# A change to a kernel

A Trainium2 kernel in Tile. Each change is traced through the code before it is run; then its result is given, and at the end why.

## The inputs

From the reference program:

~~~python
D_MODEL = 2048
BATCH = 1
SEQ = 256
DEPTH = 2
GRID_W = 64
HEAD_DIM = 128
NA_HEADS = 4
NA_WIN_ROWS = 8
NA_WIN_COLS = 16
MLA_HEADS = 6
MLA_Q_RANK = 512
MLA_KV_RANK = 256
MLA_NOPE = 128
MLA_ROPE = 64
MLA_V = 128
MLA_Q_BLOCK = 128
ROPE_THETA = 10000.0
SWA_HEADS = 6
SWA_KV_HEADS = 2
SWA_WINDOW = 128
SWA_BLOCK = 128
D_A = NA_HEADS * HEAD_DIM
D_B = MLA_HEADS * MLA_V
D_C = SWA_HEADS * HEAD_DIM
D_MIX = D_A + D_B + D_C
IN_A = 3 * D_A
IN_B = MLA_Q_RANK + MLA_KV_RANK + MLA_ROPE
IN_C = (SWA_HEADS + 2 * SWA_KV_HEADS) * HEAD_DIM
D_IN = IN_A + IN_B + IN_C
D_FF = -(-8 * D_MODEL // (3 * 256)) * 256
DEEPNORM_ALPHA = (2 * DEPTH) ** 0.25
DEEPNORM_BETA = (8 * DEPTH) ** -0.25
LN_EPS = 1e-5
RMS_EPS = 1e-6
NEG_INF = -1e30
kernel_name = "hybrid_parallel_heads_encoder"
_drawn_inputs = setup_inputs
def setup_inputs(seed: int = 0) -> dict:
    key = jax.random.key(seed)
    ks = jax.random.split(key, 20)
    L, D = DEPTH, D_MODEL
    nrm = jax.random.normal
    beta = DEEPNORM_BETA
    col_scale = np.ones((D_IN,), dtype=np.float32)
    col_scale[2 * D_A:3 * D_A] = beta
    v_c0 = IN_A + IN_B + (SWA_HEADS + SWA_KV_HEADS) * HEAD_DIM
    col_scale[v_c0:v_c0 + SWA_KV_HEADS * HEAD_DIM] = beta
    ukv_scale = np.ones((MLA_HEADS, MLA_NOPE + MLA_V), dtype=np.float32)
    ukv_scale[:, MLA_NOPE:] = beta
    ukv_scale = ukv_scale.reshape(-1)
    return {
        "x": nrm(ks[0], (BATCH, SEQ, D), jnp.float32),
        "c": nrm(ks[1], (BATCH, D), jnp.float32),
        "w_ada": nrm(ks[2], (L, D, 6 * D), jnp.float32) * (0.1 * D ** -0.5),
        "b_ada": nrm(ks[3], (L, 6 * D), jnp.float32) * 0.01,
        "w_in": nrm(ks[4], (L, D, D_IN), jnp.float32) * (D ** -0.5) * jnp.asarray(col_scale),
        "na_rpb": nrm(ks[5], (L, NA_HEADS, 2 * NA_WIN_ROWS - 1, 2 * NA_WIN_COLS - 1), jnp.float32) * 0.1,
        "mla_q_norm": 1.0 + 0.02 * nrm(ks[6], (L, MLA_Q_RANK), jnp.float32),
        "mla_kv_norm": 1.0 + 0.02 * nrm(ks[7], (L, MLA_KV_RANK), jnp.float32),
        "mla_w_uq": nrm(ks[8], (L, MLA_Q_RANK, MLA_HEADS * (MLA_NOPE + MLA_ROPE)), jnp.float32) * (MLA_Q_RANK ** -0.5),
        "mla_w_ukv": nrm(ks[9], (L, MLA_KV_RANK, MLA_HEADS * (MLA_NOPE + MLA_V)), jnp.float32) * (MLA_KV_RANK ** -0.5) * jnp.asarray(ukv_scale),
        "swa_sink": nrm(ks[10], (L, SWA_HEADS), jnp.float32) * 0.5,
        "out_norm_g": 1.0 + 0.02 * nrm(ks[11], (L, D_MIX), jnp.float32),
        "w_o": nrm(ks[12], (L, D_MIX, D), jnp.float32) * (D_MIX ** -0.5) * beta,
        "ln1_g": 1.0 + 0.02 * nrm(ks[13], (L, D), jnp.float32),
        "ln1_b": 0.02 * nrm(ks[14], (L, D), jnp.float32),
        "w_gu": nrm(ks[15], (L, D, 2 * D_FF), jnp.float32) * (D ** -0.5),
        "w_down": nrm(ks[16], (L, D_FF, D), jnp.float32) * (D_FF ** -0.5) * beta,
        "ln2_g": 1.0 + 0.02 * nrm(ks[17], (L, D), jnp.float32),
        "ln2_b": 0.02 * nrm(ks[18], (L, D), jnp.float32),
    }
def setup_inputs(seed=0):
    import zlib
    import numpy as np
    out = dict(_drawn_inputs(seed))
    spreads = {}
    factors = {'na_rpb': 3.061,
     'mla_q_norm': 8.0,
     'mla_kv_norm': 6.67,
     'swa_sink': 8.0,
     'out_norm_g': 5.299}
    for name, (base, spread) in spreads.items():
        noise = np.random.default_rng([zlib.crc32(name.encode()), seed]).standard_normal(out[name].shape)
        drawn = base * np.exp(spread * noise) if base else spread * noise
        out[name] = __import__('jax').numpy.asarray(drawn.astype(out[name].dtype))
    for name, factor in factors.items():
        out[name] = (out[name] * factor).astype(out[name].dtype)
    return out
~~~

## The kernel

This version passes the check below.

~~~python
import math
from contextlib import ExitStack
import numpy as np
import concourse.bass as bass
import concourse.tile as tile
from concourse import mybir
from concourse._compat import with_exitstack
F32 = mybir.dt.float32
F32R = mybir.dt.float32r
AF = mybir.ActivationFunctionType
ALU = mybir.AluOpType
AX = mybir.AxisListType
PSUM = bass.MemoryType.PSUM
P = 128
D = 2048
S = 256
L = 2
KT = D // P
GRID_W = 64
WIN_COLS = 16
A_HEADS = 4
B_HEADS = 6
C_HEADS = 6
C_KV = 2
ROPE = 64
D_FF = 5632
NFF = D_FF // P
FFG = 4
GSZ = NFF // FFG
ALPHA = (2 * L) ** 0.25
LN_EPS = 1e-5
RMS_EPS = 1e-6
BIG = 1e30
SC_AC = 128 ** -0.5
SC_B = 192 ** -0.5
NVEC = 96 + 64 + 4 + 2 + 16
HK = KT // 2
HB, KO = 6, 12
KS, NS = 11, 12
EARLY = (22, 20, 21, 16, 17, 18, 19, 14, 15)
def _stream0():
    seq = [(n, k) for k in range(HK) for n in range(8)]
    for j in range(HK):
        seq += [(EARLY[j], k) for k in range(HK)]
        seq += [(n, HK + j) for n in range(4)]
    for n in EARLY[HK:]:
        seq += [(n, k) for k in range(HK)]
    for n in (4, 5, 6, 7) + EARLY:
        seq += [(n, k) for k in range(HK, KT)]
    for n in range(8, 14):
        seq += [(n, k) for k in range(KT)]
    return seq
def _stream_gu0():
    seq = [(n, k) for k in range(KS) for n in range(HB)]
    for n in range(HB, NS):
        seq += [(n, k) for k in range(KS)]
    for n in range(NS):
        seq += [(n, k) for k in range(KS, KT)]
    return seq
def _stream_head():
    return [(n, k) for k in range(KO) for n in range(HB)] + [(n, k) for n in range(HB) for k in range(KO, KT)]
def _pieces(t, seq):
    ns, ks = np.array(seq).T
    b = t.reshape(-1, P, KT, P)[ns, :, ks]
    return b.reshape(-1, KT, P, P).transpose(0, 2, 1, 3).reshape(-1, P, KT * P)
T2K, T1K, RAWB, HIB = 28, 24, 4, 4
DEFER = 8
RATE = ((0.19, 0.135, 0.135), (0.04, 0.05, 0.05))
NPOOL = 4
V_ADA, V_LN1G, V_LN1B, V_LN2G, V_LN2B = 0, 96, 112, 128, 144
V_QN, V_KVN, V_GN = 160, 164, 166
C_ID, C_FOLD, C_CS, C_MASK, C_ONES, C_DIST = 0, 128, 256, 512, 576, 704
NCONST = 1088
SLOPES = [float(np.float32(2.0 ** (-8.0 * (i + 1) / C_HEADS))) for i in range(C_HEADS)]
@with_exitstack
def tile_encoder(ctx: ExitStack, tc: tile.TileContext, xT, cB, w_ada, vecs, rpb, sink, consts,
                 w_in, w_va, w_vc, w_uq, w_ukv, w_o, w_gu, w_dn, out):
    nc = tc.nc
    pe, ve, ac, po, sy = nc.tensor, nc.vector, nc.scalar, nc.gpsimd, nc.sync
    cst = ctx.enter_context(tc.tile_pool(name="cst", bufs=1))
    wp = ctx.enter_context(tc.tile_pool(name="wp", bufs=1))
    sb = ctx.enter_context(tc.tile_pool(name="sb", bufs=1))
    ps = ctx.enter_context(tc.tile_pool(name="ps", bufs=1, space=PSUM))
    def t2k(name):
        return sb.tile([P, 512], F32, tag="t2k", bufs=T2K, name=name)
    def t2kr(name):
        return sb.tile([P, 512], F32R, tag="t2k", bufs=T2K, name=name)
    def t1k(name):
        return sb.tile([P, S], F32, tag="t1k", bufs=T1K, name=name)
    def tmp(name, tag="tmp", bufs=6):
        return sb.tile([P, S], F32, tag=tag, bufs=bufs, name=name)
    def small(name, n=2):
        return sb.tile([P, n], F32, tag="small", bufs=24, name=name)
    def pg(name):
        return ps.tile([P, 512], F32, tag="g", bufs=4, name=name)
    def pa(tag, bufs, name):
        return ps.tile([P, 512], F32, tag=tag, bufs=bufs, name=name)
    cs = cst.tile([P, NCONST], F32, name="cs")
    ident = cs[:, C_ID:C_ID + P]
    fold = cs[:, C_FOLD:C_FOLD + P]
    cossin = cs[:, C_CS:C_CS + S]
    maskc = cs[:, C_MASK:C_MASK + GRID_W]
    ones = cs[:, C_ONES:C_ONES + P]
    dist = cs[:, C_DIST:C_DIST + 384]
    cond = cst.tile([P, D], F32, name="cond")
    crow = wp.tile([P, D], F32, tag="raw", bufs=RAWB, name="crow")
    sy.dma_start(out=crow[:1], in_=cB)
    vec = cst.tile([P, L * NVEC], F32, name="vec")
    sy.dma_start(out=vec, in_=vecs)
    snk = cst.tile([P, L * C_HEADS], F32, name="snk")
    nsnk = cst.tile([P, L * C_HEADS], F32, name="nsnk")
    def late_constants():
        sy.dma_start(out=cs, in_=consts)
        sy.dma_start(out=snk, in_=sink)
        ve.tensor_scalar(out=nsnk, in0=snk, scalar1=-1.0, scalar2=None, op0=ALU.mult)
    one = tmp("one")
    ve.memset(one, 1.0)
    for i in range(0, D, 512):
        cb = pg(f"cond{i}")
        pe.matmul(cb[:], lhsT=one[:1, :P], rhs=crow[:1, i:i + 512], start=True, stop=True)
        ac.activation(out=cond[:, i:i + 512], in_=cb[:], func=AF.Silu)
    xspin = cst.tile([P, 512], F32R, name="xspin")
    ac.activation(out=xspin, in_=cond[:, :512], func=AF.Copy)
    eps_ln = cst.tile([P, 1], F32, name="eps_ln")
    ve.memset(eps_ln, LN_EPS / (ALPHA * ALPHA))
    warm = cst.tile([P, 1], F32, name="warm")
    eps_rms = cst.tile([P, 1], F32, name="eps_rms")
    ve.memset(eps_rms, RMS_EPS)
    ax = cst.tile([P, KT, S], F32, name="ax")
    def vcol(l, c, n=1):
        return vec[:, l * NVEC + c:l * NVEC + c + n]
    mods = {}
    for l in range(L):
        for part in range(6):
            mods[l, part] = cst.tile([P, KT], F32, name=f"mod{l}_{part}")
    gate = [None]
    last_mm = [None]
    ada_pending = ([(0, p, k) for k in range(KT) for p in (1, 0)]
                   + [(0, 2, k) for k in range(KT)]
                   + [(0, p, k) for k in range(KT) for p in (4, 3)]
                   + [(0, 5, k) for k in range(KT)]
                   + [(1, p, k) for p in (1, 0, 2, 4, 3, 5) for k in range(KT)])
    def ada_group(l, part):
        return 1 if l == 0 and part == 1 else 4 if l == 0 else KT
    def ada_finish(l, part, c0, n):
        m = mods[l, part][:, c0:c0 + n]
        if part in (2, 5):
            ve.tensor_scalar(out=m, in0=m, scalar1=1.0, scalar2=1.0 / ALPHA, op0=ALU.add, op1=ALU.mult)
        elif part in (1, 4):
            ac.activation(out=m, in_=m, func=AF.Copy, bias=1.0)
    def ada(n):
        for _ in range(n):
            if not ada_pending:
                return
            l, part, k = ada_pending.pop(0)
            w = wp.tile([P, D], F32, tag="raw", bufs=RAWB, name=f"ada{l}_{part}_{k}")
            sy.dma_start(out=w, in_=w_ada[l, part * KT + k])
            with after(gate[0]), tc.high_priority(100 if l == 0 and part < 2 else -1000):
                ve.tensor_tensor_reduce(out=w, in0=w, in1=cond, op0=ALU.mult, op1=ALU.add, scale=1.0,
                                        scalar=vcol(l, V_ADA + part * KT + k), accum_out=mods[l, part][:, k:k + 1])
            g = ada_group(l, part)
            if k % g == g - 1:
                ada_finish(l, part, k + 1 - g, g)
    credit = [0.0, 0.0]
    def need(l, part, k=KT - 1):
        g = ada_group(l, part)
        k += g - 1 - k % g
        while (l, part, k) in ada_pending:
            ada(1)
    def pace(us):
        credit[0] += credit[1] * us
        while credit[0] >= 1.0:
            credit[0] -= 1.0
            ada(1)
    uid = [0]
    def raw_ins(i):
        return i.ins if hasattr(i, "ins") else i
    def after(*ins):
        st = ExitStack()
        for i in ins:
            if i is not None:
                st.enter_context(tc.issue_after(i))
        return st
    def wload(src, cols, splits, gates=(), lo_eng=None):
        uid[0] += 1
        u = uid[0]
        pace(5.2 * cols / 2048)
        raw = wp.tile([P, 2048], F32, tag="raw", bufs=RAWB, name=f"raw{u}")
        sy.dma_start(out=raw[:, :cols], in_=src)
        res = []
        c0 = 0
        for i, n in enumerate(splits):
            hi = wp.tile([P, 1024], F32R, tag="hi", bufs=HIB, name=f"hi{u}_{i}")
            lo = wp.tile([P, 1024], F32R, tag="lo", bufs=HIB, name=f"lo{u}_{i}")
            eng = lo_eng[i] if lo_eng else ve
            with after(*gates):
                ac.activation(out=hi[:, :n], in_=raw[:, c0:c0 + n], func=AF.Copy)
                eng.tensor_tensor(out=lo[:, :n], in0=raw[:, c0:c0 + n], in1=hi[:, :n].bitcast(F32), op=ALU.subtract)
            res.append((c0, n, hi, lo))
            c0 += n
        def get(c, n):
            for s0, m, hi, lo in res:
                if s0 <= c and c + n <= s0 + m:
                    return hi[:, c - s0:c - s0 + n], lo[:, c - s0:c - s0 + n]
            raise AssertionError
        return get
    def gemm_t(acc, get, c0, X, kts):
        for i, k in enumerate(kts):
            h, lo = get(c0 + i * P, P)
            pe.matmul(acc[:], lhsT=h, rhs=X[k][:], start=(i == 0), stop=False)
            last_mm[0] = raw_ins(pe.matmul(acc[:, :S], lhsT=lo, rhs=X[k][:, :S], start=False,
                                           stop=(i == len(kts) - 1)))
    def gemm_last(acc, get, X, kts):
        ops = []
        for i, k in enumerate(kts):
            h, lo = get(i * P, P)
            ops += [(h, X[k][:, :S]), (h, X[k][:, S:]), (lo, X[k][:, :S])]
        for i, (w, x) in enumerate(ops):
            m_ = pe.matmul(acc[:, :S], lhsT=w, rhs=x, start=(i == 0), stop=(i == len(ops) - 1))
        last_mm[0] = raw_ins(m_)
    def gemm_one(acc, get, c0, X, kts):
        for i, k in enumerate(kts):
            h, lo = get(c0 + i * P, P)
            mm_one(acc, h, lo, X[k], i == 0, i == len(kts) - 1)
    def mm_one(acc, h, lo, x, first, end):
        pe.matmul(acc[:, :S], lhsT=h, rhs=x[:, :S], start=first, stop=False)
        pe.matmul(acc[:, :S], lhsT=h, rhs=x[:, S:], start=False, stop=False)
        last_mm[0] = raw_ins(pe.matmul(acc[:, :S], lhsT=lo, rhs=x[:, :S], start=False, stop=end))
    def take(acc, dst, scale=1.0):
        ac.activation(out=dst, in_=acc[:, :S], func=AF.Copy, scale=scale)
    def take_add(acc, dst, scale=1.0):
        ve.scalar_tensor_tensor(out=dst, in0=acc[:, :S], scalar=scale, in1=dst, op0=ALU.mult, op1=ALU.add)
    def combine(acc, dst, scale=1.0):
        t = tmp(f"cmb{uid[0]}")
        if isinstance(scale, float):
            ac.activation(out=t, in_=acc[:, S:], func=AF.Copy, scale=scale)
        else:
            ac.activation(out=t, in_=acc[:, S:], func=AF.Identity, scale=scale)
        ve.scalar_tensor_tensor(out=dst, in0=acc[:, :S], scalar=scale, in1=t, op0=ALU.mult, op1=ALU.add)
    def combine_add(acc, dst, scale=1.0):
        t = tmp(f"cma{uid[0]}")
        ac.activation(out=t, in_=acc[:, S:], func=AF.Copy, scale=scale)
        po.tensor_tensor(out=dst, in0=dst, in1=t, op=ALU.add)
        ve.scalar_tensor_tensor(out=dst, in0=acc[:, :S], scalar=scale, in1=dst, op0=ALU.mult, op1=ALU.add)
    def split(u, dst):
        ac.activation(out=dst[:, :S], in_=u, func=AF.Copy)
        return ve.tensor_tensor(out=dst[:, S:], in0=u, in1=dst[:, :S].bitcast(F32), op=ALU.subtract)
    def token_stat(sums, n, cols, st):
        for j, s_ in enumerate(sums):
            for h in range(2):
                c = cols[j] + h
                last_mm[0] = raw_ins(pe.matmul(st[:, c:c + 1], lhsT=s_[:, h * P:(h + 1) * P], rhs=n, start=True,
                                               stop=True))
    inv = {}
    for nm in (512, 256, 768, 2048):
        inv[nm] = cst.tile([P, 1], F32, name=f"inv{nm}")
        ve.memset(inv[nm], 1.0 / nm)
    def rms_bcast(sumsq, n, name):
        st = pa("y", 1, f"st_{name}")
        token_stat([sumsq], inv[n], [0], st)
        r = small(f"r_{name}")
        ac.activation(out=r, in_=st[:, 0:2], func=AF.Sqrt, bias=eps_rms[:, 0:1], scale=1.0)
        ve.reciprocal(out=r, in_=r)
        dg = tmp(f"dg_{name}", "dg", 2)
        for h in range(2):
            ve.tensor_scalar(out=dg[:, h * P:(h + 1) * P], in0=ident, scalar1=r[:, h:h + 1], scalar2=None,
                             op0=ALU.mult)
        bc = pa("y", 1, f"bc_{name}")
        pe.matmul(bc[:, :S], lhsT=ones, rhs=dg[:], start=True, stop=True)
        return bc
    def acc_sq(acc_tile, src, first, name):
        if first:
            ac.activation(out=acc_tile, in_=src, func=AF.Square)
        else:
            t = tmp(name)
            ac.activation(out=t, in_=src, func=AF.Square)
            ve.tensor_tensor(out=acc_tile, in0=acc_tile, in1=t, op=ALU.add)
    def attend(name, score, bias, nsink, sinkcol, V, vcol0, yacc):
        pace(3.0)
        sc = pa("s", 2, f"s_{name}")
        score(sc)
        mn = small(f"mn_{name}")
        rs = small(f"rs_{name}")
        pp = sb.tile([P, 2, S], F32, tag="pp", bufs=2, name=f"pp_{name}")
        dg = tmp(f"dg_{name}", "dg", 2)
        for t in range(2):
            st = sc[:, t * S:(t + 1) * S]
            if bias is None:
                ve.tensor_reduce(out=mn[:, t:t + 1], in_=st, axis=AX.X, op=ALU.min)
                src = st
            else:
                ve.tensor_tensor_reduce(out=pp[:, t], in0=st, in1=bias(t), op0=ALU.add, op1=ALU.min,
                                        scale=1.0, scalar=3.0e38, accum_out=mn[:, t:t + 1])
                src = pp[:, t]
            if nsink is not None:
                ve.tensor_tensor(out=mn[:, t:t + 1], in0=mn[:, t:t + 1], in1=nsink, op=ALU.min)
            ac.activation(out=pp[:, t], in_=src, func=AF.Exp, scale=-1.0, bias=mn[:, t:t + 1],
                          accum_out=rs[:, t:t + 1])
        if nsink is not None:
            es = small(f"es_{name}")
            ac.activation(out=es, in_=mn, func=AF.Exp, scale=1.0, bias=sinkcol)
            ve.tensor_tensor(out=rs, in0=rs, in1=es, op=ALU.add)
        ve.reciprocal(out=rs, in_=rs)
        ve.tensor_scalar(out=dg[:, :P], in0=ident, scalar1=rs[:, 0:1], scalar2=None, op0=ALU.mult)
        ac.activation(out=dg[:, P:], in_=ident, func=AF.Copy, scale=rs[:, 1:2])
        ptp = pa("pt", 1, f"ptp_{name}")
        for b in range(2):
            for t in range(2):
                pe.matmul(ptp[:, b * S + t * P:b * S + (t + 1) * P], lhsT=pp[:, t, b * P:(b + 1) * P],
                          rhs=dg[:, t * P:(t + 1) * P], start=True, stop=True)
        pt = sb.tile([P, 512], F32, tag="pts", bufs=2, name=f"pt_{name}")
        ac.activation(out=pt, in_=ptp, func=AF.Copy)
        for b in range(2):
            pe.matmul(yacc, lhsT=V[b][:, vcol0:vcol0 + P], rhs=pt[:, b * S:(b + 1) * S],
                      start=(b == 0), stop=(b == 1))
    def qk_score(q, k):
        def f(sc):
            for t in range(2):
                pe.matmul(sc[:, t * S:(t + 1) * S], lhsT=q[:, t * P:(t + 1) * P], rhs=k[:], start=True, stop=True)
        return f
    def first_x(k):
        ada(2)
        if k % 4 == 0:
            sy.dma_start(out=ax[:, k:k + 4], in_=xT[:, k:k + 4])
        u = tmp(f"u0_{k}")
        ac.activation(out=u, in_=ax[:, k], func=AF.Identity, scale=mods[0, 1][:, k:k + 1],
                      bias=mods[0, 0][:, k:k + 1])
        xk = t2kr(f"X0_{k}")
        split(u, xk)
        return xk
    def rms_scale_split(raws, bc, gcol, name):
        res = []
        for i, r in enumerate(raws):
            ve.scalar_tensor_tensor(out=r, in0=r, scalar=gcol(i), in1=bc[:, :S], op0=ALU.mult, op1=ALU.mult)
            y = t2kr(f"{name}_{i}")
            split(r, y)
            res.append(y)
        return res
    def spin(name, n):
        d_ = pa("s", 2, f"spin{name}")
        with after(last_mm[0]):
            for _ in range(n):
                pe.matmul(d_[:], lhsT=xspin[:, :P], rhs=xspin[:], start=True, stop=True)
    def ln_and_next(l, which, s1, s2, last, q1, a1):
        gb = V_LN1G if which == 1 else V_LN2G
        st = pa("y", 1, f"lnst{l}_{which}")
        spin(f"a{l}_{which}", 6)
        token_stat([s1, s2], inv[2048], [0, 2], st)
        spin(f"b{l}_{which}", 6)
        m = sb.tile([P, 8], F32, tag="lnsm", bufs=2, name=f"lnm{l}_{which}")
        ac.activation(out=m[:, 4:6], in_=st[:, 0:2], func=AF.Square)
        ve.tensor_tensor(out=m[:, 4:6], in0=st[:, 2:4], in1=m[:, 4:6], op=ALU.subtract)
        ac.activation(out=m[:, 6:8], in_=m[:, 4:6], func=AF.Sqrt, bias=eps_ln[:, 0:1], scale=1.0)
        ve.reciprocal(out=m[:, 0:2], in_=m[:, 6:8])
        ve.scalar_tensor_tensor(out=m[:, 2:4], in0=st[:, 0:2], scalar=-1.0, in1=m[:, 0:2],
                                op0=ALU.mult, op1=ALU.mult)
        dg = sb.tile([P, 512], F32, tag="pts", bufs=2, name=f"lndg{l}_{which}")
        bcr = pa("pt", 1, f"lnbr{l}_{which}")
        bcn = pa("y", 1, f"lnbn{l}_{which}")
        for i in range(4):
            d_ = dg[:, i * P:(i + 1) * P]
            if i < 2:
                ve.tensor_scalar(out=d_, in0=ident, scalar1=m[:, i:i + 1], scalar2=None, op0=ALU.mult)
            else:
                ac.activation(out=d_, in_=ident, func=AF.Copy, scale=m[:, i:i + 1])
            if i % 2 == 1:
                last_mm[0] = raw_ins(pe.matmul((bcr if i == 1 else bcn)[:, :S], lhsT=ones,
                                               rhs=dg[:, (i - 1) * P:(i + 1) * P], start=True, stop=True))
        spin(f"c{l}_{which}", 7)
        gates = [(q1, a1), ()]
        if last:
            sbc = sb.tile([P, 512], F32, tag="pts", bufs=2, name="lnsbc")
            ac.activation(out=sbc[:, :S], in_=bcr[:, :S], func=AF.Copy)
            ac.activation(out=sbc[:, S:], in_=bcn[:, :S], func=AF.Copy)
            split_ = KT - NPOOL
            order = list(range(split_))
            for i in range(NPOOL):
                order.insert(3 * i + 2, split_ + i)
            done = set()
            for k in order:
                t = tmp(f"lt{l}_{which}_{k}")
                if k >= split_:
                    po.tensor_tensor(out=t, in0=ax[:, k], in1=sbc[:, :S], op=ALU.mult)
                    po.tensor_tensor(out=t, in0=t, in1=sbc[:, S:], op=ALU.add)
                else:
                    ve.tensor_tensor(out=t, in0=ax[:, k], in1=bcr[:, :S], op=ALU.mult)
                    ve.tensor_tensor(out=t, in0=t, in1=bcn[:, :S], op=ALU.add)
                ac.activation(out=ax[:, k], in_=t, func=AF.Identity, scale=vcol(l, gb + k), bias=vcol(l, gb + KT + k))
                done.add(k)
                j = k - k % 2
                if j in done and j + 1 in done:
                    sy.dma_start(out=out[:, j:j + 2], in_=ax[:, j:j + 2])
            return None, None, None
        sc_, sh_ = (mods[l, 4], mods[l, 3]) if which == 1 else (mods[l + 1, 1], mods[l + 1, 0])
        cf = cst.tile([P, 2, KT], F32, tag="cf", bufs=2, name=f"cf{l}_{which}")
        lg, lb = vcol(l, gb, KT), vcol(l, gb + KT, KT)
        def coef(k0, n):
            a_, b_ = cf[:, 0, k0:k0 + n], cf[:, 1, k0:k0 + n]
            ve.tensor_tensor(out=a_, in0=lg[:, k0:k0 + n], in1=sc_[:, k0:k0 + n], op=ALU.mult)
            ve.tensor_tensor(out=b_, in0=lb[:, k0:k0 + n], in1=sc_[:, k0:k0 + n], op=ALU.mult)
            ve.tensor_tensor(out=b_, in0=b_, in1=sh_[:, k0:k0 + n], op=ALU.add)
        by_k = l == 0 and which == 1
        if not by_k:
            coef(0, KT)
        Xn = {}
        actg = [None]
        def make(k):
            if by_k and k % 4 == 0:
                need(l, 4, k)
                need(l, 3, k)
                coef(k, 4)
            t = tmp(f"lt{l}_{which}_{k}")
            ve.tensor_tensor(out=t, in0=ax[:, k], in1=bcr[:, :S], op=ALU.mult)
            t, t_ = ax[:, k], t
            ve.tensor_tensor(out=t, in0=t_, in1=bcn[:, :S], op=ALU.add)
            u = tmp(f"lu{l}_{which}_{k}")
            xk = t2kr(f"X{l}_{which}_{k}")
            g_, b_ = cf[:, 0, k:k + 1], cf[:, 1, k:k + 1]
            if k < 2:
                a_ = raw_ins(ac.activation(out=xk[:, :S], in_=t, func=AF.Identity, scale=g_, bias=b_))
                if k == 0:
                    actg[0] = a_
                ve.tensor_scalar(out=u, in0=t, scalar1=g_, scalar2=b_, op0=ALU.mult, op1=ALU.add)
                i_ = ve.tensor_tensor(out=xk[:, S:], in0=u, in1=xk[:, :S].bitcast(F32), op=ALU.subtract)
            else:
                ac.activation(out=u, in_=t, func=AF.Identity, scale=g_, bias=b_)
                i_ = split(u, xk)
            later.append((k, l, gb))
            if k == 1:
                gates[1] = (raw_ins(i_), actg[0])
            if k == KT - 1:
                gate[0] = raw_ins(i_)
            Xn[k] = xk
            return xk
        return make, Xn, gates
    later = []
    def affine(n):
        for _ in range(min(n, len(later))):
            k, l_, gb = later.pop(0)
            ac.activation(out=ax[:, k], in_=ax[:, k], func=AF.Identity, scale=vcol(l_, gb + k),
                          bias=vcol(l_, gb + KT + k))
    def residual(l, acc, n, gate_, s1, s2, final, name, one=False):
        if final and (n == KT - 1 or one):
            ve.scalar_tensor_tensor(out=ax[:, n], in0=acc[:, :S], scalar=gate_, in1=ax[:, n], op0=ALU.mult, op1=ALU.add)
        else:
            t = tmp(f"rt_{name}")
            ac.activation(out=t, in_=acc[:, S:], func=AF.Identity, scale=gate_)
            po.tensor_tensor(out=ax[:, n], in0=ax[:, n], in1=t, op=ALU.add)
            ve.scalar_tensor_tensor(out=ax[:, n], in0=acc[:, :S], scalar=gate_, in1=ax[:, n], op0=ALU.mult, op1=ALU.add)
        if final:
            if n == 0:
                ac.activation(out=s1, in_=ax[:, n], func=AF.Copy)
                ac.activation(out=s2, in_=ax[:, n], func=AF.Square)
            else:
                q = tmp(f"rq_{name}")
                i1 = ac.activation(out=q, in_=ax[:, n], func=AF.Square)
                (ve if n == KT - 1 or one else po).tensor_tensor(out=s1, in0=s1, in1=ax[:, n], op=ALU.add)
                d1 = ve.tensor_tensor(out=s2, in0=s2, in1=q, op=ALU.add)
                return raw_ins(d1), raw_ins(i1)
        return None
    allk = list(range(KT))
    made, X, gates = first_x, {}, None
    class Stream:
        def __init__(self, seq, src, name, gates=None, one=False):
            self.seq, self.src, self.name, self.gates = seq, src, name, gates
            self.pos, self.at, self.cur, self.one = 0, -1, None, one
        def mm(self, acc, n, k, first, end):
            assert self.seq[self.pos] == (n, k)
            self.load()
            i = self.pos
            h, lo = self.cur((i % KT) * P, P)
            self.pos += 1
            if self.one:
                mm_one(acc, h, lo, X[k], first, end)
                return
            pe.matmul(acc[:], lhsT=h, rhs=X[k][:], start=first, stop=False)
            last_mm[0] = raw_ins(pe.matmul(acc[:, :S], lhsT=lo, rhs=X[k][:, :S], start=False, stop=end))
        def load(self):
            i = self.pos
            if i % KT == 0 and i != self.at:
                self.at = i
                g_ = self.gates[min(i // KT, 1)] if self.gates else ()
                self.cur = wload(self.src[i // KT], 2048, (1024, 1024), g_)
        def tile(self, n, k0, k1):
            acc = pg(f"{self.name}_{n}_{k0}")
            for k in range(k0, k1):
                self.mm(acc, n, k, k == k0, k == k1 - 1)
            return acc
    def head_block(src, made, gates, name):
        accs = [pg(f"{name}_{i}") for i in range(4)] + [pa("s", 2, f"{name}_{i}") for i in range(4, HB)]
        st = Stream(_stream_head(), src, name, gates)
        for n, k in st.seq:
            st.load()
            if k not in X:
                X[k] = made(k)
            st.mm(accs[n], n, k, k == 0, k == KT - 1)
        return accs
    st_in = Stream(_stream0(), w_in[0], "in0", one=True)
    for l in range(L):
        def w_in_tile(n, dst, scale=1.0):
            if l == 0:
                if n in EARLY:
                    take_add(st_in.tile(n, HK, KT), dst, scale)
                else:
                    take(st_in.tile(n, 0, KT), dst, scale)
                return
            get = wload(w_in[l, n], 2048, (1024, 1024))
            affine(2)
            acc = pg(f"in{l}_{n}")
            gemm_t(acc, get, 0, X, allk)
            combine(acc, dst, scale)
        def product(acc, get, c0, X_, kts, dst, scale=1.0):
            if l == 0:
                gemm_one(acc, get, c0, X_, kts)
                take(acc, dst, scale)
            else:
                gemm_t(acc, get, c0, X_, kts)
                combine(acc, dst, scale)
        def v_proj(src, width, npieces, name, p0=0, p1=None, V=None):
            acc = [pg(f"v{name}{l}_{h}_{p0}") for h in range(2)]
            per = KT // npieces
            p1 = p1 or npieces
            for p_ in range(p0, p1):
                get = wload(src[l, p_], 2048, (1024, 1024))
                for j in range(per):
                    k = p_ * per + j
                    hi, lo = get(j * width, width)
                    for h in range(2):
                        xh = X[k][:, h * P:(h + 1) * P]
                        xl = X[k][:, S + h * P:S + (h + 1) * P]
                        o = acc[h][:, :width]
                        pe.matmul(o, lhsT=xh, rhs=hi, start=(k == p0 * per), stop=False)
                        pe.matmul(o, lhsT=xh, rhs=lo, start=False, stop=False)
                        pe.matmul(o, lhsT=xl, rhs=hi, start=False, stop=(k == p1 * per - 1))
            if V is not None:
                for h in range(2):
                    ve.tensor_tensor(out=V[h][:, :width], in0=acc[h][:, :width], in1=V[h][:, :width], op=ALU.add)
                return V
            V = []
            for h in range(2):
                v = t2k(f"V{name}{l}_{h}")
                ac.activation(out=v[:, :width], in_=acc[h][:, :width], func=AF.Copy)
                V.append(v)
            return V
        qa = [t1k(f"qa{l}_{h}") for h in range(A_HEADS)]
        ka = [t1k(f"ka{l}_{h}") for h in range(A_HEADS)]
        nba = sb.tile([P, A_HEADS, 384], F32, tag="nba", bufs=1, name=f"nba{l}")
        cq = [t1k(f"cq{l}_{i}") for i in range(4)]
        ckv = [t1k(f"ckv{l}_{i}") for i in range(2)]
        kr = t1k(f"kr{l}")
        kc = [t1k(f"kc{l}_{h}") for h in range(C_KV)]
        early = dict(zip(EARLY, [kr] + ckv + cq + kc))
        def x_of(k):
            X[k] = made(k)
            return X[k]
        if l == 0:
            def others(i):
                return [pa("s", 2, f"in{l}_{i}_{j}") for j in (0, 1)] + [pa("pt", 1, f"in{l}_{i}_2"), pa("y", 1, f"in{l}_{i}_3")]
            accs = [pg(f"in{l}_{i}") for i in range(4)] + others(0)
            dsts = [(q_, -SC_AC) for q_ in qa] + [(k_, 1.0) for k_ in ka]
            for k in range(HK):
                x_of(k)
                for n in range(8):
                    st_in.mm(accs[n], n, k, k == 0, k == HK - 1)
            for acc, (d_, sc_) in zip(accs, dsts):
                take(acc, d_, sc_)
            accs = others(1)
            for j in range(HK):
                n = EARLY[j]
                take(st_in.tile(n, 0, HK), early[n])
                if j == 2:
                    Va = v_proj(w_va, 512, 4, "a", 0, 2)
                x_of(HK + j)
                for i in range(4):
                    st_in.mm(accs[i], i, HK + j, j == 0, j == HK - 1)
            for n in EARLY[HK:]:
                take(st_in.tile(n, 0, HK), early[n])
            credit[1] = RATE[l][0]
            for acc, (d_, sc_) in zip(accs, dsts):
                take_add(acc, d_, sc_)
            for n in range(4, 8):
                if n == 4:
                    late_constants()
                    sy.dma_start(out=nba, in_=rpb[l])
                take_add(st_in.tile(n, HK, KT), *dsts[n])
        else:
            sy.dma_start(out=nba, in_=rpb[l])
            X = {}
            dsts = [(q_, -SC_AC) for q_ in qa] + [(k_, 1.0) for k_ in ka]
            accs = head_block(w_in[l], made, gates, f"in{l}")
            credit[1] = RATE[l][0]
            for acc, (d_, sc_) in zip(accs, dsts):
                combine(acc, d_, sc_)
            for n in range(HB, 2 * A_HEADS):
                w_in_tile(n, *dsts[n])
        for h in range(A_HEADS):
            nv = nba[:, h].rearrange("p (r c) -> p r c", c=GRID_W)
            ve.scalar_tensor_tensor(out=nv, in0=nv, scalar=-1.0,
                                    in1=maskc.unsqueeze(1).to_broadcast([P, 6, GRID_W]),
                                    op0=ALU.mult, op1=ALU.add)
        Va = v_proj(w_va, 512, 4, "a", 2, 4, Va) if l == 0 else v_proj(w_va, 512, 4, "a")
        Y = [None] * KT
        def group(name, heads, run_head, gofs, kofs):
            ys = []
            sq = t1k(f"sq{name}{l}")
            for h in range(heads):
                yp = pa("y", 1, f"y{name}{l}_{h}")
                run_head(h, yp[:, :S])
                y = t1k(f"yr{name}{l}_{h}")
                ac.activation(out=y, in_=yp[:, :S], func=AF.Copy)
                acc_sq(sq, y, h == 0, f"ysq{name}{l}_{h}")
                ys.append(y)
            bc = rms_bcast(sq, heads * P, f"{name}{l}")
            for i, y in enumerate(rms_scale_split(ys, bc, lambda i: vcol(l, V_GN + kofs + i), f"Y{name}{l}")):
                Y[kofs + i] = y
        def head_a(h, yacc):
            attend(f"a{l}_{h}", qk_score(qa[h], ka[h]),
                   lambda t: nba[:, h, (2 - 2 * t) * GRID_W:(6 - 2 * t) * GRID_W], None, None, Va, h * P, yacc)
        group("a", A_HEADS, head_a, 0, 0)
        sqk = t1k(f"sqk{l}")
        sqq = t1k(f"sqq{l}")
        w_in_tile(22, kr)
        ve.tensor_tensor(out=kr, in0=kr, in1=cossin, op=ALU.mult)
        kpp = pa("pt", 1, f"kpp{l}")
        pe.matmul(kpp[:, :S], lhsT=fold, rhs=kr[:], start=True, stop=True)
        kpe = t1k(f"kpe{l}")
        ac.activation(out=kpe, in_=kpp[:, :S], func=AF.Copy)
        for i in range(2):
            w_in_tile(20 + i, ckv[i])
            acc_sq(sqk, ckv[i], i == 0, f"sqkt{l}_{i}")
        bc = rms_bcast(sqk, 256, f"kv{l}")
        Xkv = rms_scale_split(ckv, bc, lambda i: vcol(l, V_KVN + i), f"Xkv{l}")
        for i in range(4):
            w_in_tile(16 + i, cq[i])
            acc_sq(sqq, cq[i], i == 0, f"sqqt{l}_{i}")
        bc = rms_bcast(sqq, 512, f"q{l}")
        Xq = rms_scale_split(cq, bc, lambda i: vcol(l, V_QN + i), f"Xq{l}")
        get = wload(w_ukv[l, :, 0:1536], 1536, (768, 768))
        kn = []
        for h in range(B_HEADS):
            acc = pg(f"kn{l}_{h}")
            k_ = t1k(f"kn{l}_{h}")
            product(acc, get, h * 256, Xkv, [0, 1], k_)
            kn.append(k_)
        get = wload(w_ukv[l, :, 1536:3072], 1536, (768, 768))
        vb = sb.tile([P, 2, 768], F32, tag="nba", bufs=1, name=f"vb{l}")
        Vb = [vb[:, h] for h in range(2)]
        for h in range(2):
            for j in range(2):
                acc = pg(f"vb{l}_{h}_{j}")
                o = acc[:, :384]
                for k in range(2):
                    hi, lo = get(k * 768 + j * 384, 384)
                    xh = Xkv[k][:, h * P:(h + 1) * P]
                    xl = Xkv[k][:, S + h * P:S + (h + 1) * P]
                    pe.matmul(o, lhsT=xh, rhs=hi, start=(k == 0), stop=False)
                    pe.matmul(o, lhsT=xh, rhs=lo, start=False, stop=False)
                    pe.matmul(o, lhsT=xl, rhs=hi, start=False, stop=(k == 1))
                ac.activation(out=Vb[h][:, j * 384:(j + 1) * 384], in_=o, func=AF.Copy)
        qn, qp = [], []
        for g in range(3):
            get = wload(w_uq[l, g], 2048, (1024, 1024))
            for j in range(2):
                h = 2 * g + j
                acc = pg(f"qn{l}_{h}")
                q_ = t1k(f"qn{l}_{h}")
                product(acc, get, (2 * j) * 512, Xq, [0, 1, 2, 3], q_, -SC_B)
                qn.append(q_)
                acc = pg(f"qp{l}_{h}")
                q_ = t1k(f"qp{l}_{h}")
                product(acc, get, (2 * j + 1) * 512, Xq, [0, 1, 2, 3], q_, -SC_B)
                ve.tensor_tensor(out=q_, in0=q_, in1=cossin, op=ALU.mult)
                qp.append(q_)
        def head_b(h, yacc):
            def score(sc):
                for t in range(2):
                    o = sc[:, t * S:(t + 1) * S]
                    pe.matmul(o, lhsT=qn[h][:, t * P:(t + 1) * P], rhs=kn[h][:], start=True, stop=False)
                    pe.matmul(o, lhsT=qp[h][:, t * P:(t + 1) * P], rhs=kpe[:], start=False, stop=True)
            attend(f"b{l}_{h}", score, None, None, None, Vb, h * P, yacc)
        group("b", B_HEADS, head_b, 0, 4)
        qc = [t1k(f"qc{l}_{h}") for h in range(C_HEADS)]
        for h in range(C_KV):
            w_in_tile(14 + h, kc[h])
        for h in range(C_HEADS):
            w_in_tile(8 + h, qc[h], -SC_AC)
        Vc = v_proj(w_vc, 256, 2, "c")
        def head_c(h, yacc):
            nb = sb.tile([P, 384], F32, tag="nbc", bufs=2, name=f"nbc{l}_{h}")
            po.tensor_scalar(out=nb, in0=dist, scalar1=SLOPES[h], scalar2=None, op0=ALU.mult)
            g = h // (C_HEADS // C_KV)
            attend(f"c{l}_{h}", qk_score(qc[h], kc[g]), lambda t: nb[:, (1 - t) * P:(1 - t) * P + S],
                   nsnk[:, l * C_HEADS + h:l * C_HEADS + h + 1], snk[:, l * C_HEADS + h:l * C_HEADS + h + 1],
                   Vc, g * P, yacc)
        group("c", C_HEADS, head_c, 0, 10)
        affine(KT)
        s1 = sb.tile([P, S], F32, tag="s1", bufs=1, name=f"s1_{l}_1")
        s2 = sb.tile([P, S], F32, tag="s2", bufs=1, name=f"s2_{l}_1")
        for n in range(KT):
            need(l, 2, KT - 1 if l else n)
            if n == KT - 4:
                need(l, 3, KT - 1 if l else KT - 1 - DEFER // 2)
                credit[1] = 0.0
            get = wload(w_o[l, n], 2048, (1024, 1024))
            acc = pg(f"o{l}_{n}")
            if n == KT - 1 or l == 0:
                gemm_last(acc, get, Y, allk)
            else:
                gemm_t(acc, get, 0, Y, allk)
            r_ = residual(l, acc, n, mods[l, 2][:, n:n + 1], s1, s2, True, f"o{l}_{n}", l == 0)
            if n == KT - 3:
                lastr = r_
        made, X, gates = ln_and_next(l, 1, s1, s2, False, *lastr)
        s1 = sb.tile([P, S], F32, tag="s1", bufs=1, name=f"s1_{l}_2")
        s2 = sb.tile([P, S], F32, tag="s2", bufs=1, name=f"s2_{l}_2")
        X = {}
        parts = {}
        if l == 0:
            accs = [pg(f"gu0_h{i}") for i in range(4)] + [pa("s", 2, f"gu0_h{i}") for i in range(4, HB)]
            st_gu = Stream(_stream_gu0(), w_gu[0], "gu0", gates, one=True)
            for k in range(KS):
                for n in range(HB):
                    st_gu.load()
                    if k not in X:
                        X[k] = made(k)
                    st_gu.mm(accs[n], n, k, k == 0, k == KS - 1)
            for n in range(NS):
                parts[n] = t1k(f"gup{n}")
                take(accs[n] if n < HB else st_gu.tile(n, 0, KS), parts[n])
                if n >= HB - 1:
                    k0, k1 = [KS + (KT - KS) * (n - HB + i) // (NS - HB) for i in (1, 2)]
                    for k in range(k0, min(k1, KT)):
                        X[k] = made(k)
        else:
            head = head_block(w_gu[l], made, gates, f"gu{l}_h")
        mix = {}
        for g in range(FFG):
            credit[1] = RATE[l][1 if g == 0 else 2]
            H = []
            for j in range(GSZ):
                f = g * GSZ + j
                hs = []
                for w in range(2):
                    if 2 * f + w in parts:
                        u = parts[2 * f + w]
                        take_add(st_gu.tile(2 * f + w, KS, KT), u)
                        hs.append(u)
                        continue
                    if 2 * f + w < HB and l:
                        acc = head[2 * f + w]
                    else:
                        get = wload(w_gu[l, 2 * f + w], 2048, (1024, 1024))
                        acc = pg(f"gu{l}_{f}_{w}")
                        gemm_t(acc, get, 0, X, allk)
                    u = t1k(f"gu{l}_{f}_{w}")
                    combine(acc, u)
                    hs.append(u)
                if 2 * f >= NS:
                    affine(2)
                ac.activation(out=hs[0], in_=hs[0], func=AF.Silu)
                ve.tensor_tensor(out=hs[1], in0=hs[0], in1=hs[1], op=ALU.mult)
                hk = t2kr(f"H{l}_{f}")
                split(hs[1], hk)
                H.append(hk)
                if g == FFG - 1:
                    for n in range(2 * j, min(2 * j + 2, KT)):
                        need(l, 5, KT - 1 if l else n)
                        ve.scalar_tensor_tensor(out=ax[:, n], in0=mix[n], scalar=mods[l, 5][:, n:n + 1],
                                                in1=ax[:, n], op0=ALU.mult, op1=ALU.add)
            c1 = (GSZ + 1) // 2
            credit[1] = RATE[l][2]
            for n in range(KT):
                if g == FFG - 1 and n == 2:
                    ac.activation(out=warm, in_=eps_ln, func=AF.Sqrt)
                if g == FFG - 1 and n == KT - 5:
                    if l + 1 < L:
                        need(l + 1, 0)
                        need(l + 1, 1)
                    credit[1] = 0.0
                get = wload(w_dn[l, g, n], GSZ * P, (c1 * P, (GSZ - c1) * P))
                acc = pg(f"dn{l}_{g}_{n}")
                if g == FFG - 1 and n == KT - 1:
                    gemm_last(acc, get, H, list(range(GSZ)))
                else:
                    gemm_t(acc, get, 0, H, list(range(GSZ)))
                if g < FFG - 1:
                    if g == 0:
                        mix[n] = t1k(f"mix{l}_{n}")
                        combine(acc, mix[n])
                    else:
                        combine_add(acc, mix[n])
                    continue
                r_ = residual(l, acc, n, mods[l, 5][:, n:n + 1], s1, s2, g == FFG - 1, f"dn{l}_{g}_{n}")
                if n == KT - 3:
                    lastr = r_
        made, X, gates = ln_and_next(l, 2, s1, s2, l == L - 1, *lastr)
_OUT = (P, KT, S)
def _feature_cols(a):
    a = np.asarray(a)
    return a.reshape(-1, P).T
def _lhs_tiles(w):
    k, n = w.shape
    t = w.reshape(k // P, P, n // P, P).transpose(2, 1, 0, 3)
    return np.ascontiguousarray(t).reshape(n // P, P, k)
def _pack(inp):
    f = {k: np.asarray(v) for k, v in inp.items()}
    a = {}
    a["xT"] = np.ascontiguousarray(f["x"][0].T.reshape(KT, P, S).transpose(1, 0, 2))
    a["cB"] = np.ascontiguousarray(f["c"].reshape(1, D))
    a["w_ada"] = np.ascontiguousarray(f["w_ada"].transpose(0, 2, 1)).reshape(L, 96, P, D)
    vecs = []
    for l in range(L):
        for nm in ("b_ada", "ln1_g", "ln1_b", "ln2_g", "ln2_b", "mla_q_norm", "mla_kv_norm", "out_norm_g"):
            vecs.append(_feature_cols(f[nm][l]))
    a["vecs"] = np.ascontiguousarray(np.concatenate(vecs, axis=1))
    nrel = 2 * WIN_COLS - 1
    pad = np.zeros((L, A_HEADS, 15, 2 * GRID_W - 1), np.float32)
    lo = GRID_W - WIN_COLS
    pad[..., lo:lo + nrel] = f["na_rpb"]
    rel = np.arange(GRID_W)[None, :] - np.arange(GRID_W)[:, None] + GRID_W - 1
    toep = pad[..., rel]
    halves = [toep[:, :, 5 - j:11 - j].transpose(0, 3, 1, 2, 4) for j in range(2)]
    a["rpb"] = np.ascontiguousarray(np.concatenate(halves, axis=1)).reshape(L, P, A_HEADS, 384)
    a["sink"] = np.ascontiguousarray(np.broadcast_to(f["swa_sink"].reshape(1, L * C_HEADS), (P, L * C_HEADS)))
    con = np.zeros((P, NCONST), np.float32)
    con[:, C_ID:C_ID + P] = np.eye(P)
    con[:, C_FOLD:C_FOLD + P] = np.tile(np.eye(ROPE), (2, 2))
    half = ROPE // 2
    invf = np.float32(10000.0) ** (-np.arange(half, dtype=np.float32) / np.float32(half))
    ang = np.arange(S, dtype=np.float32)[None, :] * invf[:, None].astype(np.float32)
    co, si = np.cos(ang), np.sin(ang)
    con[:, C_CS:C_CS + S] = np.concatenate([co, co, -si, si], axis=0)
    col = np.arange(GRID_W)
    c0 = np.clip(col - WIN_COLS // 2, 0, GRID_W - WIN_COLS)
    inside = (col[None, :] >= c0[:, None]) & (col[None, :] < c0[:, None] + WIN_COLS)
    con[:, C_MASK:C_MASK + GRID_W] = np.tile(np.where(inside, 0.0, BIG), (2, 1))
    con[:, C_ONES:C_ONES + P] = 1.0
    dist = np.abs(np.arange(P)[:, None] - (np.arange(384)[None, :] - P)).astype(np.float32)
    con[:, C_DIST:C_DIST + 384] = np.where(dist <= P, dist, np.float32(1e34))
    a["consts"] = con
    w_in, w_va, w_vc, w_uq, w_ukv, w_o, w_gu, w_dn = [], [], [], [], [], [], [], []
    for l in range(L):
        w = f["w_in"][l]
        b0, c0_ = 1536, 1536 + 832
        kr = w[:, b0 + 768:b0 + 832]
        krs = np.concatenate([kr, kr[:, half:], kr[:, :half]], axis=1)
        wt = np.concatenate([w[:, 0:1024], w[:, c0_:c0_ + 1024], w[:, b0:b0 + 768], krs], axis=1)
        t = _lhs_tiles(wt)
        if l == 0:
            t = _pieces(t, _stream0())
        else:
            t[:HB] = _pieces(t, _stream_head())
        w_in.append(t)
        va = w[:, 1024:1536].reshape(4, 4, P, 512).transpose(0, 2, 1, 3)
        w_va.append(va.reshape(4, P, 2048))
        vc = w[:, c0_ + 1024:c0_ + 1280].reshape(2, 8, P, 256).transpose(0, 2, 1, 3)
        w_vc.append(vc.reshape(2, P, 2048))
        uq = f["mla_w_uq"][l].reshape(512, B_HEADS, 192)
        pe_ = uq[:, :, 128:]
        uq = np.concatenate([uq, pe_[:, :, half:], pe_[:, :, :half]], axis=2).reshape(512, B_HEADS * 256)
        t = _lhs_tiles(uq).reshape(3, 4, P, 512).transpose(0, 2, 1, 3)
        w_uq.append(t.reshape(3, P, 2048))
        ukv = f["mla_w_ukv"][l].reshape(256, B_HEADS, 256)
        kn = _lhs_tiles(np.ascontiguousarray(ukv[:, :, :128]).reshape(256, 768)).transpose(1, 0, 2).reshape(P, 1536)
        vv = np.ascontiguousarray(ukv[:, :, 128:]).reshape(2, P, 768).transpose(1, 0, 2).reshape(P, 1536)
        w_ukv.append(np.concatenate([kn, vv], axis=1))
        wo = f["w_o"][l].reshape(KT, P, D).reshape(D, D)
        w_o.append(_lhs_tiles(wo))
        g = _lhs_tiles(f["w_gu"][l]).reshape(2, NFF, P, D)
        g = np.ascontiguousarray(g.transpose(1, 0, 2, 3)).reshape(2 * NFF, P, D)
        m, seq = (HB, _stream_head()) if l else (NS, _stream_gu0())
        g[:m] = _pieces(g, seq)
        w_gu.append(g)
        d = f["w_down"][l].reshape(FFG, GSZ, P, KT, P).transpose(0, 3, 2, 1, 4)
        w_dn.append(d.reshape(FFG, KT, P, GSZ * P))
    for nm, ls in (("w_in", w_in), ("w_va", w_va), ("w_vc", w_vc), ("w_uq", w_uq), ("w_ukv", w_ukv),
                   ("w_o", w_o), ("w_gu", w_gu), ("w_dn", w_dn)):
        a[nm] = np.ascontiguousarray(np.stack(ls))
    return a
_ORDER = ["xT", "cB", "w_ada", "vecs", "rpb", "sink", "consts", "w_in", "w_va", "w_vc", "w_uq",
          "w_ukv", "w_o", "w_gu", "w_dn"]
def kernel(**inputs):
    import concourse.bacc as bacc
    from concourse.bass_utils import run_bass_kernel_spmd
    packed = _pack(inputs)
    nc = bacc.Bacc("TRN2", target_bir_lowering=False, num_devices=1)
    arrays, args = {}, []
    for nm in _ORDER:
        arr = packed[nm]
        arrays[f"in_{nm}"] = arr
        args.append(nc.dram_tensor(f"in_{nm}", arr.shape, mybir.dt.from_np(arr.dtype), kind="ExternalInput").ap())
    args.append(nc.dram_tensor("out_0", _OUT, F32, kind="ExternalOutput").ap())
    with tile.TileContext(nc) as tc:
        tile_encoder(tc, *args)
    r = run_bass_kernel_spmd(nc, [arrays], core_ids=[0])
    o = np.asarray(r.results[0]["out_0"])
    return np.ascontiguousarray(o.transpose(2, 1, 0)).reshape(1, S, D)
~~~

## The check

Each version is built for the chip and then run in the instruction-level simulator with its race detector on. The run must end, and the outputs must be finite and agree with the reference within bounds. A version can fail by a data race, a semaphore race, a deadlock, NaN or inf, wrong values, a read of memory that it has not written, or a refusal by the build. The simulator fills memory that was never written with NaN and refuses most reads of bytes that still belong to an earlier tile. Tile gives a tile its slot at its first write; tiles of one tag take their slots in the order in which the code first writes them, while other ready work may be reordered; a deadlock over slots is found when the kernel is built. The race detector takes semaphore waits and drains, with what follows from them, as order. Queue order serves between TensorE's matmuls and transposes, except in the row-tile case below; on another engine it does not order a compute instruction's write after an earlier compute instruction's read, whatever the distance. It also counts as data races, when nothing orders them, two engines on one PSUM bank and 32-partition quadrant, reads included; two matmuls from different row tiles of one tiling mode into one bank and quadrant; and two Pool instructions in which different Q7 cores both read or both write the same 16 partitions, the cores being counted from each operand's start partition. A wait on an engine's compute instruction covers its earlier compute instructions. Most reads of SBUF or PSUM bytes last written under another tensor's name are refused, padding included.

## Change 1, to the kernel above

~~~diff
--- before.py
+++ after.py
@@ -148,6 +148,17 @@
             ve.tensor_scalar(out=m, in0=m, scalar1=1.0, scalar2=1.0 / ALPHA, op0=ALU.add, op1=ALU.mult)
         elif part in (1, 4):
             ac.activation(out=m, in_=m, func=AF.Copy, bias=1.0)
+    waiting = []
+    def ada_pass(l, part, k, w):
+        ve.tensor_tensor_reduce(out=w, in0=w, in1=cond, op0=ALU.mult, op1=ALU.add, scale=1.0,
+                                scalar=vcol(l, V_ADA + part * KT + k), accum_out=mods[l, part][:, k:k + 1])
+        g = ada_group(l, part)
+        if k % g == g - 1:
+            ada_finish(l, part, k + 1 - g, g)
+    def ada_flush(ins=None, left=0):
+        while len(waiting) > left:
+            with after(gate[0], ins), tc.high_priority(-1000):
+                ada_pass(*waiting.pop(0))
     def ada(n):
         for _ in range(n):
             if not ada_pending:
@@ -155,18 +166,20 @@
             l, part, k = ada_pending.pop(0)
             w = wp.tile([P, D], F32, tag="raw", bufs=RAWB, name=f"ada{l}_{part}_{k}")
             sy.dma_start(out=w, in_=w_ada[l, part * KT + k])
-            with after(gate[0]), tc.high_priority(100 if l == 0 and part < 2 else -1000):
-                ve.tensor_tensor_reduce(out=w, in0=w, in1=cond, op0=ALU.mult, op1=ALU.add, scale=1.0,
-                                        scalar=vcol(l, V_ADA + part * KT + k), accum_out=mods[l, part][:, k:k + 1])
-            g = ada_group(l, part)
-            if k % g == g - 1:
-                ada_finish(l, part, k + 1 - g, g)
+            if l == 0 and part < 2:
+                with tc.high_priority(100):
+                    ada_pass(l, part, k, w)
+            else:
+                waiting.append((l, part, k, w))
+                ada_flush(None, 1)
     credit = [0.0, 0.0]
     def need(l, part, k=KT - 1):
         g = ada_group(l, part)
         k += g - 1 - k % g
         while (l, part, k) in ada_pending:
             ada(1)
+        if any(w[:3] == (l, part, k) for w in waiting):
+            ada_flush()
     def pace(us):
         credit[0] += credit[1] * us
         while credit[0] >= 1.0:
@@ -195,9 +208,12 @@
             eng = lo_eng[i] if lo_eng else ve
             with after(*gates):
                 ac.activation(out=hi[:, :n], in_=raw[:, c0:c0 + n], func=AF.Copy)
-                eng.tensor_tensor(out=lo[:, :n], in0=raw[:, c0:c0 + n], in1=hi[:, :n].bitcast(F32), op=ALU.subtract)
+                i_ = eng.tensor_tensor(out=lo[:, :n], in0=raw[:, c0:c0 + n], in1=hi[:, :n].bitcast(F32),
+                                       op=ALU.subtract)
             res.append((c0, n, hi, lo))
             c0 += n
+            if i == 0:
+                ada_flush(raw_ins(i_))
         def get(c, n):
             for s0, m, hi, lo in res:
                 if s0 <= c and c + n <= s0 + m:
~~~

### Trace

1. The hunks, in the diff's order.
   - Hunk 1 adds the list `waiting`, `ada_pass` (the old reduce plus `ada_finish`) and `ada_flush(ins, left)`, which traces held passes under `after(gate[0], ins)` at priority -1000. It touches `raw` tiles, `mods`, `cond` and `vec`.
   - Hunk 2 makes `ada` run the pass at once for layer 0, parts 0 and 1 (priority 100, no gate). Otherwise it holds the pass and flushes down to one.
   - Hunk 2 also makes `need` flush everything when the wanted entry is held.
   - Hunk 3 keeps the `lo` subtract as `i_` and calls `ada_flush(raw_ins(i_))` after the first half of each `wload`.
   - No shape, tag, buffer count, PSUM bank or operand changes.

2. Names and closures. `ada_flush` uses `after`, which is defined further down in the function, and `wload` uses `raw_ins`. The first call of `ada` comes from `first_x`, reached in the layer loop, when all are bound. `waiting` is only mutated by `append` and `pop(0)`, so no local rebinding arises. In `need`, the `w` of the generator is a tuple `(l, part, k, tile)`, and `w[:3] == (l, part, k)` compares three with three. `ada_pass(*waiting.pop(0))` passes four arguments to four parameters. `after` skips `None`, so `ada_flush(None, 1)` is legal.

3. Operands. The `tensor_tensor_reduce` is unchanged, on VectorE, with everything in SBUF. Every `wload` call omits `lo_eng`, so `eng` is `ve`. The edge to `i_` is therefore an edge on the passes' own engine. `ada_finish` now lies inside the block. Its `ve.tensor_scalar` gets the edge and its `ac.activation` does not, yet that activation reads `mods` written by the reduces, a dependency tracked through the tile.

4. Can a held pass be consumed before it is traced? That would read `mods` never written, or not yet finished. The first 32 pending entries are `(0,1,k),(0,0,k)`. `first_x(k)` calls `ada(2)`, so trip 0 pops `(0,1,0),(0,0,0)`, trip 7 pops k=7 and trip 15 pops k=15. Could `pace` shift this? `credit[1]` is 0.0 until `credit[1] = RATE[l][0]`, after all 16 `x_of` calls. All 32 take the immediate branch, and with group size 1 `ada_finish` for part 1 is traced before the `ac.activation` that reads `mods[0, 1]`. Closed for layer 0's first projection.

5. `need(0, 2, n)` in the `w_o` loop. For n=0, g=4, so k becomes 3.
   - If `(0,2,3)` is still pending, `ada(1)` runs until it is popped. Each call leaves at most one held, so 0..2 are flushed and `(0,2,3)` is held. The `any` test is then true and `ada_flush()` empties the list. `ada_finish(0,2,0,4)` is traced there, before `residual` reads the column.
   - If `pace` popped it earlier and it is the held one, the same test flushes it.
   - If something was popped after it, `ada_flush(None, 1)` has already traced it, since the list is FIFO.
   - For n=15, k=15, which was already the target at n=12.

6. `need(0,4,k); need(0,3,k)` in `make`, k=0,4,8,12. Pending alternates `(0,4,j),(0,3,j)`. For k=4 the target is 7: popping through `(0,4,7)` traces `(0,3,6)` on the way and flushes `(0,4,7)`. Then `(0,3,7)` is popped, found held and flushed. `coef(4, 4)` follows. For k=12 the targets are 15, likewise. The early call `need(0, 3, 11)` at n=12 also ends flushed.

7. The whole-row groups of layer 1, and part 5 of layer 0.
   - `need(1,0)` runs to `(1,0,15)`. Part 1 is ahead of part 0 in the list, so `(1,1,15)` is traced by then, and `need(1,1)` finds nothing pending or held.
   - `need(1,3)` at n=12 of layer 1's `w_o` loop covers parts 4 and 3, since 4 precedes 3.
   - `need(0,5,n)` and `need(1,5)` stand in the last `g` before `scalar_tensor_tensor` reads `mods[l, 5]`. For j=0..7 they cover n=0..15.
   - The last entry `(1,5,15)` is either flushed by a `wload` or by that `need`, so no pass is lost.

8. Could the held tile starve the `raw` tag of its four slots? Each held tile has its slot from its DMA, and its releasing reader is traced later. Take a `wload` whose `pace` pops one entry t.
   - DMA t, then `waiting = [t]`. Then the raw tile t+1 is loaded, hi and lo of its first half are traced, and `ada_flush` traces pass t.
   - At the first write of t+1 only t has an untraced reader; the other three slots belong to tiles whose readers are all traced earlier. If slots rotate, t+4 needs t, and pass t was traced before t+2.
   - If `pace` pops two, t and t+1, pass t is traced inside the second `ada`, before t+2.
   - In `attend` no `wload` follows, but a second `ada` flushes the first. A single held tile sitting through a whole group of heads keeps one slot of four, and the next `wload` flushes it.
   - In `need`'s long loops at most one older tile is held when a new DMA is traced.

   So no allocation waits on a pass that is traced behind more than one later raw tile.

9. Do the new edges close a cycle? Pass t waits on lo(t+1, half 0). That subtract waits on its raw DMA, on a `hi`/`lo` slot freed by matmuls of earlier `wload`s, and possibly on `gates`. Those matmuls need `X`, `Xkv`, `Xq`, `Y` or `H` made earlier, and their `mods` come from passes traced earlier still. The subtract never needs tile t. The raw DMA for t+1 needs a slot, which by step 8 is freed without pass t. Hence lo(t+1) can run while t is held.

10. `gate[0]` is read at flush time, not at pop time. It may now be a newer split than when the DMA was traced. It is set in `make(15)`, which is traced before any flush that sees it. Could that split need the held pass? It needs `coef`, which stands behind `need`, and `need` has flushed what it reads. The `coef` columns of the `by_k` case were flushed under the older gate. All edges point backward in trace order.

11. Races. A NoSync edge adds order only on VectorE. The pass still reads `w` after its DMA, and the next DMA into that slot follows the tile's release, which depends on all accessors. Tile places those waits. The Trainium skill's page on VectorE warns that a read after a write on that engine needs a semaphore despite the drain. The chain reduce then `ada_finish` shares `mods`, so it is tracked as before. Both SBUF inputs of the reduce, `w` and `cond`, start at partition 0, so the quadrant hazard does not arise. No PSUM access moved.

12. Values. Each pass computes the same sum into the same column, once. Immediate passes drop `after(gate[0])`, but `gate[0]` is `None` whenever layer 0's parts 0 and 1 run, because `make(15)` of a later stage sets it. Priority 100 now also covers their `ada_finish`, which affects scheduling only.

13. Weighing. The riskiest new access is the consumer of a `mods` column whose pass is still held; `if any(w[:3] == (l, part, k) for w in waiting): ada_flush()` closes it. The next risk is a slot deadlock on `raw`, closed by `ada_flush(None, 1)` and by the flush in every `wload`. What remains is the scheduler's unseen handling of low priority together with two edges. The forecast is that the version passes.

Verdict before the run: it passes the check (chance of passing: 90 in 100).

### Result

The version passed the check. It also gave the right result on a Trainium2 chip.

## Why change 1 passed

A near version deadlocked:

~~~text
DeadlockException: Deadlock detected!
Tile nbc0_2_2935 (needed by I-2936, InstTensorScalarPtr from kernel.py::705) is waiting for a slot of tag 'nbc' of pool 'sb' (bufs=2); all of that tag's slots are held by nbc0_0_2861, nbc0_1_2897.
Tile raw18_1458 (needed by I-1459, InstDMACopy from kernel.py::201) is waiting for a slot of tag 'raw' of pool 'wp' (bufs=4); all of that tag's slots are held by ada0_2_3_1276, ada0_2_4_1305, ada0_2_5_1365, ada0_2_6_1456.
If the tiles on a line above must be live at the same time, raise bufs= for their tag or give some of them another tag.
  line 908, in kernel: with tile.TileContext(nc) as tc:
~~~

From that version to this one:

~~~diff
--- before.py
+++ after.py
@@ -156,6 +156,6 @@
         if k % g == g - 1:
             ada_finish(l, part, k + 1 - g, g)
-    def ada_flush(ins=None):
-        while waiting:
+    def ada_flush(ins=None, left=0):
+        while len(waiting) > left:
             with after(gate[0], ins), tc.high_priority(-1000):
                 ada_pass(*waiting.pop(0))
@@ -172,4 +172,5 @@
             else:
                 waiting.append((l, part, k, w))
+                ada_flush(None, 1)
     credit = [0.0, 0.0]
     def need(l, part, k=KT - 1):
~~~

The place that could most easily have broken is the `raw` tag, which has only four slots. A held tile occupies a slot from its DMA until its reduce has run. `wload` traces held passes with `ada_flush(raw_ins(i_))`, so each such pass is ordered behind the `lo` subtract of the `raw` tile just loaded. If held tiles own all four slots, that tile cannot get a slot, its subtract cannot run, and the passes that would free the slots wait on that subtract.

The near version's message shows this. `raw18_1458` waits for a slot of `raw`, all held by `ada0_2_3`, `ada0_2_4`, `ada0_2_5` and `ada0_2_6`. There `ada_flush` ran only from `wload` and `need`, while `attend` also calls `pace(3.0)` with no `wload`. Likely three passes piled up across heads and the fourth came from the `pace` of `raw18`'s own `wload`. The `nbc` line is likely downstream of the same stall.

Here `ada` ends its else branch with `ada_flush(None, 1)`. A second pop traces the older pass without the subtract edge, so a `wload` can put at most one held tile behind its subtract, and three slots stay free of that cycle. The bound follows from the code; the slot rule is Tile's and the message states the wait. `need` flushes the last held pass before `mods` is read.

The trace in hindsight. The forecast was right. Step 8 decided it: "pass t is traced inside the second `ada`, before t+2", and step 9 drew the absence of a cycle from it.

Step 6 is false in its worked case: "For k=4 the target is 7: popping through `(0,4,7)`". `need(0, 3, 11)` at n=12 of the `w_o` loop runs before `make`, and leaves both parts through 11 popped and flushed; only k=12 can still find entries pending.

Step 10 is false in "flushed under the older gate": until layer 0's first `make(15)`, `gate[0]` is `None`, so those passes had no gate.

The passed check settles step 13's doubt about low priority with two edges for the simulator, and the chip run gave the right result.

To carry over. When a change delays the reader of a tile and orders it behind work on a later tile of the same tag, count how many delayed tiles can pile up along every path that loads without flushing, and compare that with `bufs`.
